# A change to a kernel

A Trainium2 kernel in raw Bass. Each change is traced through the code before it is run; then its result is given, and at the end why.

## The inputs

From the reference program:

~~~python
D_MODEL = 1024
BATCH = 1
SEQ = 256
DEPTH = 2
DEC_BATCH = 8
DEC_SEQ = 4
PAST_LEN = 1024
PAGE_SIZE = 128
HEAD_DIM = 64
MIX_W = D_MODEL
CONV_CH = MIX_W // 4
CONV_WIDTH = 31
ATTN_GROUPS = ((128, 1), (512, 4), (2048, 16))
HEADS_PER_GROUP = (MIX_W - CONV_CH) // 2 // HEAD_DIM // len(ATTN_GROUPS)
ATTN_HEADS = HEADS_PER_GROUP * len(ATTN_GROUPS)
ATTN_W = ATTN_HEADS * HEAD_DIM
ATTN_SCALE = HEAD_DIM ** -0.5
RWKV_HEADS = (MIX_W - CONV_CH - ATTN_W) // HEAD_DIM
RWKV_W = RWKV_HEADS * HEAD_DIM
LORA_DECAY = 64
LORA_AAA = 64
LORA_GATE = 128
LNX_EPS = 64e-5
ROPE_THETA = 10000.0
MEM_TOKENS = 256
XATTN_HEADS = 4
XATTN_HEAD_DIM = D_MODEL // XATTN_HEADS
D_FF = 2816
NORM_EPS = 1e-6
A_COLS = 2 * CONV_CH
B_COLS = 3 * ATTN_W
C_COLS = 3 * RWKV_W + LORA_DECAY + LORA_AAA + LORA_GATE
IN_COLS = A_COLS + B_COLS + C_COLS
F32 = jnp.float32
kernel_name = 'hymba_conv_dilated_rwkv7_macaron_step'
~~~

The reference program's inputs, by name, type and shape:

~~~text
x_prompt: float32 [1, 256, 1024]
x_sample: float32 [8, 4, 1024]
cache_conv: float32 [2, 8, 30, 256]
cache_win1_k: float32 [2, 8, 128, 2, 64]
cache_win1_v: float32 [2, 8, 128, 2, 64]
cache_win2_k: float32 [2, 8, 512, 2, 64]
cache_win2_v: float32 [2, 8, 512, 2, 64]
cache_win3_k: float32 [2, 8, 1024, 2, 64]
cache_win3_v: float32 [2, 8, 1024, 2, 64]
state_shift: float32 [2, 8, 1408]
state_wkv: float32 [2, 8, 6, 64, 64]
cache_mem_k: float32 [2, 8, 256, 4, 256]
cache_mem_v: float32 [2, 8, 256, 4, 256]
mem_prompt: float32 [1, 256, 1024]
ffn1_norm: float32 [2, 1024]
ffn1_w_gate: float32 [2, 1024, 2816]
ffn1_w_up: float32 [2, 1024, 2816]
ffn1_w_down: float32 [2, 2816, 1024]
mix_norm: float32 [2, 1024]
w_in: float32 [2, 1024, 3072]
w_out: float32 [2, 1024, 1024]
conv_w: float32 [2, 31, 256]
conv_b: float32 [2, 256]
conv_ln_g: float32 [2, 256]
conv_ln_b: float32 [2, 256]
rwkv_shift_mix: float32 [2, 1408]
rwkv_w0: float32 [2, 384]
rwkv_w_up: float32 [2, 64, 384]
rwkv_a0: float32 [2, 384]
rwkv_a_up: float32 [2, 64, 384]
rwkv_g_up: float32 [2, 128, 384]
rwkv_k_k: float32 [2, 384]
rwkv_k_a: float32 [2, 384]
rwkv_r_k: float32 [2, 6, 64]
rwkv_lnx_g: float32 [2, 384]
rwkv_lnx_b: float32 [2, 384]
xattn_norm: float32 [2, 1024]
mem_norm: float32 [2, 1024]
xattn_w_q: float32 [2, 1024, 1024]
xattn_w_kv: float32 [2, 1024, 2048]
xattn_w_o: float32 [2, 1024, 1024]
ffn2_norm: float32 [2, 1024]
ffn2_w_gate: float32 [2, 1024, 2816]
ffn2_w_up: float32 [2, 1024, 2816]
ffn2_w_down: float32 [2, 2816, 1024]
final_norm: float32 [1024]
~~~

## The kernel

This version passes the check below. Parts that the changes do not touch are left out, as marked.

~~~python
from contextlib import ExitStack
import numpy as np
import concourse.bass as bass
from concourse import mybir
F32 = mybir.dt.float32
F32R = mybir.dt.float32r
ALU = mybir.AluOpType
ACT = mybir.ActivationFunctionType
AX_X = mybir.AxisListType.X
P = 128
DEPTH, D_MODEL, D_FF = 2, 1024, 2816
TP, DEC_BATCH, DEC_SEQ = 256, 8, 4
TS = DEC_BATCH * DEC_SEQ
T = TP + TS
PAST_LEN = 1024
MEM = 256
KT = D_MODEL // P
# ... lines 18 to 22 left out
G = len(GROUPS)
CACHED = tuple(min(w, PAST_LEN) for w, _ in GROUPS)
# ... lines 25 to 32 left out
K_SEQ = tuple(reversed(range(KT)))
# ... lines 34 to 37 left out
IN_BANKS = tuple((n + 4) % 7 for n in range(7))
# ... lines 39 to 41 left out
NC_TILES = 11
IN_TILES = 24
IN_SEQ = (10, 11, 12, 13, 14, 15, *range(10), *range(16, IN_TILES))
SLAB = 2048
# ... lines 46 to 48 left out
COPY_BEHIND = tuple(("ffn1", _n) for _n in (4, 9, 14)) + tuple(("ffn2", _n) for _n in (3, 8, 13))
EARLY = KT // 2
PRESUM = {"ffn1": KT - 1, "mix": EARLY, "xattn": KT - 1, "ffn2": KT - 1}
# ... lines 52 to 55 left out
STAGES = (("ffn1", 33), ("in", 12), ("wink", 4), ("winv", 4), ("out", 4), ("q", 4), ("kv", 8),
          ("memk", 8), ("memv", 8), ("o", 4), ("ffn2", 33))
UNIT = SLAB // 2
NW = 3
VALUE_ORDER = (4, 5, 0, 1, 2, 3, 6, 7)
CACHES = ("wink", "winv", "memk", "memv")
def read_whole(name, i):
    return name in CACHES or (name == "kv" and i < K_SLABS)
ORDER = [(_name, _i) for _name, _n in STAGES for _i in range(_n)]
# ... lines 65 to 68 left out
for _i, _next in ((3, ("wink", 0)), (2, ("wink", 2)), (1, ("winv", 0)), (0, ("out", 2))):
    ORDER.remove(("kv", _i))
    ORDER.insert(ORDER.index(_next), ("kv", _i))
for _i in range(V_EARLY):
    ORDER.remove(("kv", K_SLABS + _i))
    ORDER.insert(ORDER.index(("q", 0)), ("kv", K_SLABS + _i))
# ... lines 75 to 82 stand in the diff
ORDER += PARKED
SLAB_AT = {key: n for n, key in enumerate(ORDER)}
UNITS, NUNIT, UNIT_OF_SLAB = {}, 0, {}
for _n, (_name, _i) in enumerate(ORDER):
    if not read_whole(_name, _i):
# ... lines 88 to 90 left out
def value_unit(i):
    return UNIT_OF_SLAB[SLAB_AT["kv", K_SLABS + i // 2]] + i % 2
# ... lines 93 to 102 left out
for _name, _n in (("ffn1", 8), ("mix", 8), ("xattn", 8), ("mem", 8), ("ffn2", 8), ("final", 8), ("conv_w", 2 * TAPS),
                  ("conv_b", 2), ("conv_g", 2), ("conv_beta", 2), ("shift", NC_TILES), ("w0", J), ("a0", J),
# ... lines 105 to 109 left out
for _name, _n in (("ident", P), ("ones", P), ("heads", P), ("turn", P), ("cos", T), ("sin", T), ("mask", 2 * G * TP),
                  ("mask_s", G * (P + TS)), ("ident64", HD), ("level1", 2 * HD), ("levels", len(LEVELS) * HD), ("strict", P), ("upper", P),
# ... lines 112 to 114 left out
def constants():
# ... lines 116 to 120 left out
    put("ident", np.eye(P))
# ... lines 122 to 155 left out
    put("ident64", blocks(np.eye(P)))
# ... lines 157 to 176 left out
    def done(self, ins, name=None):
        if ins is not self.last:
            n = 1 + self.left_out
            self.n += n
            ins.then_inc(self.sem, n)
            self.last, self.left_out = ins, 0
        if name is not None and self.recording:
            assert self.at.setdefault(name, self.n) == self.n, name
        return ins
# ... lines 186 to 197 left out
    def value(self, l, name):
        return l * self.total + (self.total + (self.known.get(name, 1) if self.known else 1))
# ... lines 200 to 203 left out
def program(nc, x_in, mem_in, stream, small, consts, conv_hist, wkv_in, copies, outs, known=None):
    (y_out, conv_out, kv_out, shift_out, wkv_p_out, wkv_s_out, memk_out, memv_out) = outs
    known = known or {}
    with ExitStack() as ctx:
# ... lines 208 to 211 left out
        banks8 = ctx.enter_context(nc.psum_tensor("bank", [P, 8, 512], F32))
        bank = [banks8[:, i, :] for i in range(8)]
        slots = sb("slots", [P, NSLOT, SLAB])
# ... lines 215 to 236 left out
        def c(name, n, rows=P, at=0):
            return con[0:rows, CON[name] + at:CON[name] + at + n]
        ident, ones, heads = c("ident", P), c("ones", P), c("heads", P)
# ... lines 240 to 270 left out
        qx = take(KT, T)
        xq_lo = over("xq_lo", top[0], KT, T)
        pxT = take(4, 2, TP)
        top[0] += KT * T - KT * MEM
        vx = take(2, 4 * MEM)
        oxs = take(256)
        xstat = take(4, 9)
        top[0] = EXTRA_AT - KT * MEM - 24
# ... lines 279 to 285 stand in the diff
        qz_own = qz.rearrange("p k (b c) -> p k b c", b=DEC_BATCH)[:, :, :, 0:DEC_SEQ]
        hm_lo = over("hm_lo", top[0], KT, MEM)
        assert top[0] + KT * MEM <= ARENA
        mem_in_at, mem_sq_at = 17200, 19304
        memx = arena[:, mem_in_at:mem_in_at + KT * MEM].rearrange("p (k t) -> p k t", k=KT)
        mem_sq = arena[:, mem_sq_at:mem_sq_at + KT * MEM].rearrange("p (k t) -> p k t", k=KT)
        pz = qx.rearrange("p k t -> p (k t)")[:, 0:2 * DEC_BATCH * 132].rearrange("p (k c) -> p k c", k=2)
# ... lines 293 to 295 left out
        xs = take(NC_TILES, T)
        qkv = take(3 * G, T)
# ... lines 298 to 317 left out
        k2 = xs[:, C_K:C_K + J, :]
# ... lines 319 to 326 left out
        blocks1 = [xs[:, 0:8, :].rearrange("p c t -> p (c t)")[:, i * HC:(i + 1) * HC] for i in range(6)]
# ... lines 328 to 344 left out
        top[0] = base2
        vtok = tok[:, 0:2, :].rearrange("p c (g d) -> p c g d", g=G)
        vtok_s = tok[:, 2, :].rearrange("p (g d) -> p g d", g=G)
        sp_ = take(2, G * TP)
# ... lines 349 to 354 stand in the diff
        top[0] = astat_at
        astat = take(4, 6)
        def per_chunk(start):
            flat = arena[:, start:start + 2 * 4 * CHUNKS].rearrange("p (e c) -> p e c", e=2)
# ... lines 359 to 370 left out
        tensor_done, vector_done, scalar_done = sem("tensor_done"), sem("vector_done"), sem("scalar_done")
# ... lines 372 to 385 left out
        parked_landed = [sem(f"parked_landed{i}") for i in range(len(PARKED))]
        stored = sem("stored")
        copied = sem("copied")
        TL, VL, SL, PL = (Line(s, known.get(n)) for s, n in ((tensor_done, "t"), (vector_done, "v"), (scalar_done, "s"),
                                                             (pool_done, "p")))
        store_known = known.get("stores", {})
        stores = {}
        def store_value(l, name):
            return l * (16 * NSTORE) + 16 * store_known.get(name, 1)
        block = ctx.enter_context(nc.Block())
        @block.sync
        def _(sp):
            first, gains = CON["turn"], PAR["conv_w"]
            sp.dma_start(slots[:, 0, 0:UNIT], stream[0, 0, :, 0:UNIT]).then_inc(unit_landed, 16)
            sp.dma_start(par_all[:, 0, 0:gains], small[:, 0, 0:gains]).then_inc(par_landed, 16)
            sp.dma_start(x[:, 0:EARLY], x_in[:, 0:EARLY]).then_inc(x_landed[0], 16)
            sp.wait_ge(unit_landed, 16)
            sp.dma_start(x[:, EARLY:], x_in[:, EARLY:]).then_inc(x_landed[1], 16)
            sp.dma_start(slots[:, 0, UNIT:], stream[0, 0, :, UNIT:]).then_inc(slab_landed[0], 16)
            sp.wait_ge(x_landed[0], 16)
            sp.dma_start(con[:, 0:first], consts[:, 0:first]).then_inc(start_landed, 16)
            flat = stream.rearrange("l n p c -> (l n) p c")
            for l in range(DEPTH):
                for n in range(0 if l else 1, NSLAB):
                    held = n - NSLOT if n >= NSLOT else n + NSLOT * (ROUNDS - (n >= REST))
                    line, name = (VL, ("lo", UNIT_OF_SLAB[held] + 1)) if held in UNIT_OF_SLAB else (TL, ("slab", held))
                    sp.wait_ge(line.sem, line.value(l, name) if n >= NSLOT else line.value_before(l, name))
                    sp.dma_start(slots[:, n % NSLOT, :], stream[l, n]).then_inc(slab_landed[n % NSLOT], 16)
                    if l == 0 and n == NSLOT + 4:
                        sp.dma_start(con[:, first:], consts[:, first:]).then_inc(con_landed, 16)
# ... lines 416 to 425 stand in the diff
                        sp.dma_start(dst[l], src[l]).then_inc(copied, 16)
            per = KT // Y_PARTS
            for part in range(Y_PARTS):
                k = slice(part * per, (part + 1) * per)
                sp.wait_ge(vector_done, VL.value(DEPTH - 1, ("final", "h", k.stop - 1)))
                sp.dma_start(y_out[:, k], h[:, k]).then_inc(y_stored, 16)
            sp.wait_ge(copied, 16 * 6 * DEPTH)
            sp.wait_ge(y_stored, 16 * Y_PARTS)
        @block.gpsimd
        def _(pool):
            n_stores = [0]
            def store(dst, src, name):
                pool.dma_start(dst, src).then_inc(stored, 16)
# ... lines 439 to 449 left out
            for l in range(DEPTH):
# ... lines 451 to 497 left out
                PL.done(nc.gpsimd.memset(qbd, 0.0), "q_clear")
                pool.wait_ge(vector_done, VL.value(l, "shift_out"))
                store(shift_out[l], shift_o, "shift")
                pool.wait_ge(vector_done, VL.value(l, "roped"))
                pool.wait_ge(scalar_done, SL.value(l, ("in", IN_TILES - 1)))
                store(kv_out[l], qkv[:, G:3 * G, :], "kv")
# ... lines 504 to 507 left out
                pool.wait_ge(stored, store_value(l, "wkv_s"))
                pool.wait_ge(vector_done, VL.value(l, "rwkv_out"))
# ... lines 510 to 512 left out
                presum(l, "xattn", PRESUM["xattn"], sqx)
                pool.wait_ge(scalar_done, SL.value(l, ("kx", K_SEQ[-1])))
                store(memk_out[l], kx, "memk")
                pool.wait_ge(scalar_done, SL.value(l, ("vx", 7)))
                pool.wait_ge(tensor_done, TL.value(l, "oxs"))
                store(memv_out[l], vx, "memv")
# ... lines 519 to 521 left out
            pool.wait_ge(stored, 16 * NSTORE * DEPTH)
# ... lines 523 to 556 left out
        def _(pe):
# ... lines 558 to 563 left out
            for l in range(DEPTH):
# ... lines 565 to 569 left out
                def arrived(n):
                    if n >= NSLAB:
                        pe.wait_ge(parked_landed[n - NSLAB], 16 * l + 16)
                        return parked[n - NSLAB]
                    pe.wait_ge(*landed(l, n))
                    return slots[:, n % NSLOT, :]
                def split(u, k):
                    pe.wait_ge(vector_done, VL.value(l, ("lo", u)) if u >= EARLY_UNITS else VL.value(l - 1, ("next", "lo", u)))
                    return tuple(w.rearrange("p (k c) -> p k c", k=k) for w in w_halves(l, u))
# ... lines 579 to 582 left out
                def sum_squares(tag, n=T, squares=sq):
# ... lines 584 to 592 left out
                    TL.done(i, (tag, "ss"))
                def memory_sum():
# ... lines 595 to 599 left out
                    TL.done(mm(bank[7][:, 0:MEM], ones, mem_sq[:, 0, :], start=True, stop=True), ("mem", "ss"))
# ... lines 601 to 638 left out
                def columns(tag, first, tiles, src, src_name, banks, reader, waits_at=0, part=range(KT)):
                    for t in tiles:
                        b = banks[t % len(banks)]
                        if part[0] == 0:
                            claim(b, reader(t))
# ... lines 644 to 649 left out
                        if part[-1] == KT - 1:
                            TL.done(i, ("unit", first + t))
                            TL.done(i, (tag, "cols", t))
# ... lines 653 to 661 left out
                def project_raw(n):
# ... lines 663 to 670 left out
                    TL.done(i, ("in", "cols", n))
# ... lines 672 to 681 left out
                for kind, rows, off, src in ((0, slice(0, 64), 0, tmp[0:64, 0, :]), (1, slice(64, P), 0, xs[64:P, C_LO, :]),
                                             (2, slice(0, P), J * P, xs[:, C_G, :])):
# ... lines 684 to 706 left out
                def vt(j, ct):
                    return xs[:, C_V + j, ct * P:(ct + 1) * P] if ct < 2 else xs[:, C_V + j, TP:T]
# ... lines 709 to 713 left out
                def pair(ct, kind, banks):
                    for hh in range(2):
                        claim(banks[hh], (VL, ("pair", ct, kind, hh)))
                    for j in range(J):
                        for hh in range(2):
                            i = mm(bank[banks[hh]][:, j * P:(j + 1) * P], hh_rows(tile(pair_of[kind][0], j, ct), hh),
                                   hh_rows(tile(pair_of[kind][1], j, ct), hh), start=True, stop=True)
                            if j == J - 1:
                                TL.done(i, ("pair", ct, kind, hh))
                def token_rows(ct, kind, b):
                    claim(b, (SL, ("tok", ct, kind)))
                    for j in range(J):
                        s_ = vt(j, ct) if kind == 2 else tile((b_p, k_p)[kind], j, ct)
                        i = nc.tensor.transpose(bank[b][:, j * P:(j + 1) * P], s_, ident)
# ... lines 728 to 789 left out
                def right_sides(ct):
                    claim(6, (SL, ("r", ct)))
                    pe.wait_ge(scalar_done, SL.value(l, ("tok", ct, 2)))
                    pe.wait_ge(vector_done, VL.value(l, ("pair", ct, 2, 1)))
                    if ct:
                        pe.wait_ge(vector_done, VL.value(l, ("state", 0)))
                    for j in range(J):
                        o = bank[6][:, j * P:(j + 1) * P]
                        if ct:
                            mm(o, tile(a_p, j, ct), st[:, j * P:(j + 1) * P], start=True, stop=False, skip_group_check=True)
                        for hh in range(2):
                            i = mm(o[:, hh * HD:(hh + 1) * HD], lak[:, hh, j * P:(j + 1) * P],
                                   toks[ct][:, 2, j * P + hh * HD:j * P + (hh + 1) * HD], start=ct == 0, stop=True,
                                   skip_group_check=True)
# ... lines 804 to 813 left out
                def outputs_and_state(ct):
# ... lines 815 to 818 left out
                    pe.wait_ge(vector_done, VL.value(l, ("pair", ct, 4, 1)))
                    for j in range(J):
                        o = bank[4][:, j * P:(j + 1) * P]
                        if ct:
                            mm(o, st[:, j * P:(j + 1) * P], tile(r_p, j, ct), start=True, stop=False, skip_group_check=True)
                        for n in range(2):
                            for hh in range(2):
                                s_ = slice(j * P + hh * HD, j * P + (hh + 1) * HD)
                                oo = bank[4][hh * HD:(hh + 1) * HD, j * P:(j + 1) * P]
                                mm(oo, toks[ct][:, 2, s_] if n else um[:, s_], (lrk if n else lrb)[:, hh, j * P:(j + 1) * P],
                                   start=ct == 0 and n == 0, stop=n == 1, skip_group_check=True)
# ... lines 830 to 833 left out
                def turn(i6):
# ... lines 835 to 840 left out
                    i = mm(bank[b][:, 0:T], c("turn", P), qkv[:, i6, :], start=True, stop=True)
                    TL.done(i, ("turn", i6))
                piece = [0]
                def keys_on(n):
                    for _ in range(n):
# ... lines 846 to 848 left out
                        if k == 0:
                            claim(b, (SL, ("kx", t)))
                        if at == 0:
                            pe.wait_ge(scalar_done, SL.value(l, ("mem", "h", k)))
                        w = arrived(SLAB_AT["kv", t // 2]).rearrange("p (o k c) -> p o k c", o=2, k=KT)
                        i = mm(bank[b][:, 0:MEM], w[:, t % 2, k, :], hm[:, k, :], start=k == 0, stop=k == KT - 1)
                        piece[0] += 1
                    if k == KT - 1:
                        TL.done(i, ("k", "cols", t))
                        if t % 2 == 0:
                            TL.done(i, ("slab", SLAB_AT["kv", t // 2]))
# ... lines 860 to 876 left out
                pair(0, 2, (2, 3))
                for m in range(1, len(LEVELS)):
# ... lines 879 to 881 left out
                    if m < 3:
                        pair(0, 2 + m, (2, 3))
# ... lines 884 to 897 left out
                pair(1, 2, (2, 3))
                outputs_and_state(0)
                token_rows(1, 0, 7)
                pair(1, 3, (2, 3))
                pair(1, 4, (0, 1))
# ... lines 903 to 924 left out
                for j in range(J):
                    for n, src in enumerate((b_p, k_p)):
                        i = mm(bank[2][n * TS:(n + 1) * TS, j * P:(j + 1) * P], tile(src, j, 2), ident, start=True, stop=True)
                TL.done(i, ("tok", 2, 0))
                claim(3, (SL, ("tok", 2, 2)))
                for j in range(J):
                    i = mm(bank[3][TS:2 * TS, j * P:(j + 1) * P], vt(j, 2), ident, start=True, stop=True)
# ... lines 932 to 935 left out
                for j in range(J):
                    for b_ in range(DEC_BATCH):
                        col = TP + b_ * DEC_SEQ
                        for hh in range(2):
                            o = 2 * (j * TS + b_ * DEC_SEQ)
                            i = mm(bank[5][hh * HD:(hh + 1) * HD, o:o + 2 * DEC_SEQ].rearrange("p (q t) -> p q t", q=2),
                                   hh_rows(wkv_s[:, j, b_], hh), hh_rows(ar[:, :, j, col:col + DEC_SEQ], hh),
                                   start=j == 0 and b_ == 0, stop=False, skip_group_check=True)
# ... lines 944 to 948 left out
                def value_rows(ct):
                    n, rows = (P, slice(ct * P, (ct + 1) * P)) if ct < 2 else (TS, slice(TP, T))
                    claim(4, (SL, ("vtok", ct)))
                    for g in range(G):
                        i = nc.tensor.transpose(bank[4][0:n, g * P:(g + 1) * P], qkv[:, 2 * G + g, rows], ident)
# ... lines 954 to 986 left out
                for j in range(J):
                    o = bank[6][0:TS, j * P:(j + 1) * P]
                    mm(o, tmp_s[:, j * TS:(j + 1) * TS], ident, start=True, stop=False, skip_group_check=True)
                    for hh in range(2):
                        i = mm(o[:, hh * HD:(hh + 1) * HD], sm[TS:2 * TS, hh, 2, j * TS:(j + 1) * TS],
                               uv2[TS:2 * TS, j * P + hh * HD:j * P + (hh + 1) * HD], start=False, stop=True,
                               skip_group_check=True)
# ... lines 994 to 1007 left out
                for j in range(J):
                    for hh in range(2):
                        s_ = slice(j * P + hh * HD, j * P + (hh + 1) * HD)
                        oo = state_reads(1)[hh * HD:(hh + 1) * HD, j * DEC_BATCH:(j + 1) * DEC_BATCH]
                        i = mm(oo, uv2[0:2 * TS, s_], bt(sm[0:2 * TS, hh, 3, j * TS:(j + 1) * TS]), start=False, stop=True,
                               skip_group_check=True)
# ... lines 1014 to 1062 left out
                def scores(u):
# ... lines 1064 to 1066 left out
                    for g in range(G):
# ... lines 1068 to 1071 left out
                        i = mm(bank[b][:, o:o + n], qkv[r_, g, qt * P:(qt + 1) * P], qkv[r_, G + g, 0:n], start=True, stop=True)
                        if (qt == 1 and g == 1) or g == 2:
                            TL.done(i, ("scores", u, int(g == 2)))
                def turn_probs(u):
                    hh, qt = divmod(u, 2)
                    for kt in range(qt + 1):
                        claim(4 + kt, (SL, ("pT", u, kt)))
                        pe.wait_ge(vector_done, VL.value(l, ("probs", u)))
                        for g in range(G):
                            i = nc.tensor.transpose(bank[4 + kt][:, g * P:(g + 1) * P],
                                                    sp_[:, u % 2, g * (qt + 1) * P + kt * P:g * (qt + 1) * P + (kt + 1) * P], ident)
                        TL.done(i, ("pT", u, kt))
                def apply_probs(u):
# ... lines 1085 to 1087 left out
                    for g in range(G):
                        for kt in range(qt + 1):
                            pe.wait_ge(scalar_done, SL.value(l, ("pT", u, kt)))
                            i = mm(bank[b][hh * HD:(hh + 1) * HD, g * P:(g + 1) * P], vtok[:, kt, g, hh * HD:(hh + 1) * HD],
# ... lines 1092 to 1097 stand in the diff
                        pe.wait_ge(vector_done, VL.value(l, "q_rows"))
# ... lines 1099 to 1115 stand in the diff
                scores(1)
                conv_spread()
                ln_spread()
                next_states(2)
# ... lines 1120 to 1129 left out
                scores(3)
                apply_probs(1)
                keys_on(2)
                cache_scores(3)
# ... lines 1134 to 1139 stand in the diff
                keys_on(5)
                claim(3, (SL, "psT"))
                claim(4, (SL, "psn"))
                pe.wait_ge(vector_done, VL.value(l, "s_probs"))
                for g in range(G):
                    o = g * (P + TS)
                    i = nc.tensor.transpose(bank[3][:, g * 64:(g + 1) * 64], ss[0:64, o:o + P], ident[0:64, 0:64])
                TL.done(i, "psT")
                for g in range(G):
                    o = g * (P + TS)
                    i = nc.tensor.transpose(bank[4][0:TS, g * 64:(g + 1) * 64], ss[0:64, o + P:o + P + TS], ident[0:64, 0:64])
                TL.done(i, "psn")
                claim(5, (SL, "s_out"))
                pe.wait_ge(scalar_done, SL.value(l, "psn"))
                for g in range(G):
                    mm(bank[5][0:64, g * P:(g + 1) * P], psn[0:TS, g, :], vtok_s[0:TS, g, :], start=g == 0, stop=False,
                       skip_group_check=True)
                pe.wait_ge(scalar_done, SL.value(l, "psT"))
                for pair_ in range(4):
# ... lines 1159 to 1167 stand in the diff
                other_tiles = (0, 1, *range(2 + G, KT))
                def out_part(t, tiles):
                    hi, lo_ = split(UNITS["out"] + t, KT)
                    for k in tiles:
# ... lines 1172 to 1175 left out
                for t in range(NW):
                    claim(t, (VL, ("x_out", t)))
                for t in range(2):
                    out_part(t, other_tiles)
# ... lines 1180 to 1186 stand in the diff
                pe.wait_ge(vector_done, VL.value(l, "attn_lo"))
                for t in range(NW):
                    i = out_part(t, attn_tiles)
                    TL.done(i, ("unit", UNITS["out"] + t))
                    TL.done(i, ("out", "cols", t))
# ... lines 1192 to 1211 left out
                sum_squares("xattn", squares=sqx)
                for n in range(V_EARLY):
                    values(n)
                columns("q", UNITS["q"], range(KT), (xq_hi, xq_lo), lambda k: (VL, ("xattn", "x_lo", k)), range(7),
                        lambda t: (VL, ("qx", t)))
                def sample_scores(b_):
# ... lines 1218 to 1220 left out
                    for half in range(2):
                        for hd in range(4):
                            dt = 2 * hd + half
                            i = mm(bank[4][hd * 32:(hd + 1) * 32, 0:MEM], qz[:, dt, b_ * 32:(b_ + 1) * 32], w[:, dt, :],
                                   start=b_ == 0 and half == 0, stop=b_ == DEC_BATCH - 1 and half == 1, skip_group_check=True)
                    TL.done(i, ("slab", SLAB_AT["memk", b_]))
                    if b_ == DEC_BATCH - 1:
                        TL.done(i, ("xs", 8))
                pe.wait_ge(scalar_done, SL.value(l, ("kx", K_SEQ[-1])))
                for u in range(8):
# ... lines 1231 to 1233 left out
                    pe.wait_ge(vector_done, VL.value(l, ("qx", 2 * hd + 1)))
                    for dt in range(2):
                        i = mm(bank[hd][:, qt * MEM:(qt + 1) * MEM], qx[:, 2 * hd + dt, qt * P:(qt + 1) * P], kx[:, 2 * hd + dt, :],
                               start=dt == 0, stop=dt == 1)
                    TL.done(i, ("xs", u))
# ... lines 1239 to 1245 left out
                def probs_T(u):
# ... lines 1247 to 1249 left out
                    for kt in range(2):
                        i = nc.tensor.transpose(bank[b][:, kt * P:(kt + 1) * P], px[:, u, kt * P:(kt + 1) * P], ident)
                    TL.done(i, ("xpT", u))
                def prompt_half(hd, half):
# ... lines 1254 to 1259 left out
                    for kt in range(2):
                        i = mm(bank[hd][:, half * TP:(half + 1) * TP], vx[:, kt, dt * P:(dt + 1) * P], pxT[:, hd, kt, :],
# ... lines 1262 to 1267 left out
                def sample_values(batches):
                    for b_ in batches:
# ... lines 1270 to 1272 left out
                        w = arrived(SLAB_AT["memv", b_]).rearrange("p (k c) -> p k c", k=2)
                        for kt in range(2):
                            for hd in range(4):
                                i = mm(bank[5][hd * 32:(hd + 1) * 32, 0:256], pz[:, kt, b_ * P + hd * 32:b_ * P + (hd + 1) * 32],
                                       w[:, kt, hd * 256:(hd + 1) * 256], start=b_ == VALUE_ORDER[0] and kt == 0,
                                       stop=b_ == VALUE_ORDER[-1] and kt == 1, skip_group_check=True)
                        TL.done(i, ("slab", SLAB_AT["memv", b_]))
# ... lines 1280 to 1297 left out
                for d in range(2):
                    i = nc.tensor.transpose(bank[4][:, d * P:(d + 1) * P], oxs[:, d * P:(d + 1) * P], ident)
# ... lines 1300 to 1310 left out
            TL.done(i, ("final", "ss"))
        @block.scalar
        def _(act):
# ... lines 1314 to 1317 left out
            def copy(out, in_, name=None):
                return SL.done(nc.scalar.copy(out, in_), name)
# ... lines 1320 to 1344 left out
            for l in range(DEPTH):
# ... lines 1346 to 1357 left out
                def root(tag, rs_, n):
                    SL.done(fn(warm, con[:, CON["ones"]:CON["ones"] + 1], ACT.Sqrt))
                    act.wait_ge(tensor_done, TL.value(l, (tag, "ss")))
# ... lines 1361 to 1433 left out
                SL.done(fn(xs[:, t, 0:TP], f_p[:, t, 1:], ACT.Copy, scale=keep_own[:, t:t + 1]))
                SL.done(fn(bt(xs[:, t, TP:T]), f_s[:, t, :, 1:], ACT.Copy, scale=keep_own[:, t:t + 1]), ("in", t))
                for n in (NW + 4, NW + 5):
                    split(UNITS["in"] + n)
                def project(n):
                    t, b = IN_SEQ[n], IN_BANKS[n % 7] if n < FIRST_LATE else LATE_BANKS[n % 2]
                    act.wait_ge(tensor_done, TL.value(l, ("in", "cols", n)))
                    if t < NC_TILES:
                        copy(f_p[:, t, 1:], bank[b][:, 0:TP])
                        copy(f_s[:, t, :, 1:], bt(bank[b][:, TP:T]))
                        SL.done(fn(xs[:, t, :], bank[b][:, 0:T], ACT.Copy, scale=keep_own[:, t:t + 1]), ("in", t))
                    else:
                        copy(qkv[:, t - 15, :], bank[b][:, 0:T], ("in", t))
# ... lines 1447 to 1449 left out
                act.wait_ge(vector_done, VL.value(l, ("xs", C_G)))
                SL.done(fn(tmp[:, 1, :], xs[:, C_G, :], ACT.Tanh, scale=0.5), "g_tanh")
                SL.done(fn(tmp[0:64, 0, :], xs[0:64, C_LO, :], ACT.Tanh), "lo_tanh")
# ... lines 1453 to 1466 left out
                act.wait_ge(vector_done, VL.value(l, ("xs", C_K + J - 1)))
                if l == 0:
                    act.wait_ge(mem_stored, 16)
                for j in range(J):
                    SL.done(fn(w_c[:, j, :], xs[:, C_K + j, :], ACT.Square, scale=par_all[:, l, PAR["k_k"] + j:PAR["k_k"] + j + 1]),
# ... lines 1472 to 1568 left out
                def keys_out(t):
                    act.wait_ge(tensor_done, TL.value(l, ("k", "cols", t)))
                    copy(kx[:, t, :], bank[7 if t != K_SEQ[-1] else 1][:, 0:MEM], ("kx", t))
# ... lines 1572 to 1630 left out
                def turned(u):
                    for kt in range(u % 2 + 1):
                        act.wait_ge(tensor_done, TL.value(l, ("pT", u, kt)))
                        copy(spT[:, u % 2, :, kt, :], bank[4 + kt][:, 0:G * P].rearrange("p (g c) -> p g c", g=G), ("pT", u, kt))
# ... lines 1635 to 1650 left out
                act.wait_ge(vector_done, VL.value(l, "rwkv_out"))
                copy(h_hi[:, 0:2, :], h[:, 0:2, :])
                copy(h_hi[:, 5:5 + J, :], h[:, 5:5 + J, :], "mix_hi")
                attended(0)
                probs(2)
                turned(1)
                attended(1)
# ... lines 1658 to 1663 stand in the diff
                SL.done(fn(ss[0:64], ss[0:64], ACT.Exp, scale=ATTN_SCALE, bias=astat[0:64, 1, 4:5],
                           accum_out=astat[0:64, 2, 4:5]), ("exp", 4))
                attended(3)
                act.wait_ge(tensor_done, TL.value(l, "psn"))
# ... lines 1668 to 1674 left out
                        o = 160 + 4 * hh + 34 * t2
                        copy(p_own[:, :, :, o:o + 2], ps[:, 2, :, :, hh, 2 * t2:2 * t2 + 2], "psT" if (hh, t2) == (1, 1) else None)
                act.wait_ge(scalar_done, SL.value(l, ("attn", 3)))
                copy(h_hi[:, 2:2 + G, 0:TP], h[:, 2:2 + G, 0:TP], "attn_hi_p")
# ... lines 1679 to 1685 stand in the diff
                    r_ = slice(hh * HD, (hh + 1) * HD)
                    o6 = bank[6][r_, 0:G * 64].rearrange("p (g e d h t) -> p g e d h t", g=G, e=2, d=4, h=2)
                    for g in range(G):
                        copy(h[r_, 2 + g, TP:T].rearrange("p (d e t) -> p e d t", e=2, t=DEC_SEQ), o6[:, g, :, :, hh],
# ... lines 1690 to 1697 left out
                act.wait_ge(stored, store_value(l, "wkv_s"))
                for k in range(KT):
                    out_done(k)
                    gained_hi(l, "xattn", k, "xattn", xq_hi)
                    square("xattn", x, T, k, sqx)
# ... lines 1703 to 1705 left out
                root("xattn", rs, T)
# ... lines 1707 to 1730 left out
                def probs_T(u):
                    act.wait_ge(tensor_done, TL.value(l, ("xpT", u)))
                    copy(pxT[:, u // 2, :, (u % 2) * P:(u % 2 + 1) * P], bank[6 + u % 2][:, 0:2 * P].rearrange("p (k c) -> p k c", k=2),
# ... lines 1734 to 1768 left out
                act.wait_ge(stored, store_value(l, "memv"))
# ... lines 1770 to 1778 left out
        def _(dve):
# ... lines 1780 to 1805 left out
            for l in range(DEPTH):
# ... lines 1807 to 1904 left out
                D(ts(keep_own, par[:, PAR["shift"]:PAR["shift"] + NC_TILES], -1.0, 1.0, ALU.mult, ALU.add))
# ... lines 1906 to 1918 left out
                def shifted(t):
                    dve.wait_ge(scalar_done, SL.value(l, ("in", t)))
                    D(stt(xs[:, t, 0:TP], f_p[:, t, 0:TP], pr("shift", t), xs[:, t, 0:TP], ALU.mult, ALU.add))
                    own = bt(xs[:, t, TP:T])
                    D(stt(own, f_s[:, t, :, 0:DEC_SEQ], pr("shift", t), own, ALU.mult, ALU.add), ("xs", t))
                def gate_in(ch):
                    n = 2 + 2 * ch
                    dve.wait_ge(tensor_done, TL.value(l, ("in", "cols", n)))
# ... lines 1927 to 1945 left out
                dve.wait_ge(tensor_done, TL.value(l, ("in", "cols", RAW - 1)))
                D(tt(qkv[:, 0, :], bank[IN_BANKS[RAW - 1]][:, 0:T], rs[:], ALU.mult), ("raw", RAW - 1))
# ... lines 1948 to 1980 left out
                def keys():
                    for j in range(J):
                        dve.wait_ge(tensor_done, TL.value(l, ("kk_spread", j)))
                        D(stt(kk[:, j, :], xs[:, C_K + j, :], pr("k_k", j), bank[SPREAD_BANKS[j]][:, 0:T], ALU.mult, ALU.mult),
# ... lines 1985 to 1988 left out
                def bonus():
                    settle()
                    for j in range(J):
                        D(stt(oT[:, j, :], xs[:, C_R + j, :], pr("r_k", j), k2[:, j, :], ALU.mult, ALU.mult), ("rkr", j))
# ... lines 1993 to 2000 left out
                def receptances():
                    D(tt(r_p, xs[:, C_R:C_R + J, :], w_c, ALU.mult), "k_and_r")
# ... lines 2003 to 2005 left out
                def gate():
                    dve.wait_ge(scalar_done, SL.value(l, "g_tanh"))
                    D(ts(xs[:, C_G, :], tmp[:, 1, :], 0.5, 0.5, ALU.mult, ALU.add), "lo_gate")
# ... lines 2009 to 2012 left out
                def pair(ct, kind, banks):
                    for hh in range(2):
                        src = j3(bank[banks[hh]][:, 0:J * P])
                        dve.wait_ge(tensor_done, TL.value(l, ("pair", ct, kind, hh)))
                        D(tt(j3((lak, lrb, lrk)[kind - 2][:, hh]), src, b3(c("strict" if kind == 2 else "upper", P)), ALU.mult),
                          ("pair", ct, kind, hh))
# ... lines 2019 to 2026 left out
                def first_level(ct):
# ... lines 2028 to 2035 left out
                    D(tt(h6(xm[ct]), h6(xm[ct]), b3(c("ident64", HD), 2 * J), ALU.add), ("x0", ct))
                    D(tt(h6(tm[ct]), h6(tm[ct]), b3(c("ident64", HD), 2 * J), ALU.add), ("t0", ct))
# ... lines 2038 to 2063 left out
                def rope(i6):
                    dve.wait_ge(tensor_done, TL.value(l, ("turn", i6)))
                    D(tt(turned, bank[2 + i6 % 2][:, 0:T], c("sin", T), ALU.mult), ("rope", i6))
                    D(tt(qkv[:, i6, :], qkv[:, i6, :], c("cos", T), ALU.mult))
                    settle()
                    D(tt(qkv[:, i6, :], qkv[:, i6, :], turned, ALU.add), "roped" if i6 == 2 * G - 1 else None)
# ... lines 2070 to 2122 left out
                pair(0, 2, (2, 3))
                for m in range(1, len(LEVELS)):
# ... lines 2125 to 2129 left out
                    if m < 3:
                        pair(0, 2 + m, (2, 3))
# ... lines 2132 to 2137 left out
                pair(1, 2, (2, 3))
                taps(POOL_TAPS, POOL_TAPS + 2)
                state(0)
                pair(1, 3, (2, 3))
                pair(1, 4, (0, 1))
# ... lines 2143 to 2146 left out
                def own(g, hh):
                    return qkv[hh * HD:(hh + 1) * HD, g, TP:T].rearrange("p (d e t) -> p e d t", e=2, t=DEC_SEQ)
                def query_rows():
                    dve.wait_ge(pool_done, PL.value(l, "q_clear"))
                    q6 = qbd.rearrange("p g (e d h t) -> p g e d h t", e=2, d=4, h=2)
# ... lines 2152 to 2162 left out
                i32 = ident[0:TS, 0:TS]
# ... lines 2164 to 2201 left out
                D(tt(bon, bon, xs[:, C_V:C_V + J, :], ALU.mult))
                next_states(0)
                def mixed():
# ... lines 2205 to 2208 left out
                    for ch in range(2):
                        D(stt(h[:, ch, :], ycv[:, ch, :], pr("conv_beta", ch), yc2[:, ch, :], ALU.add, ALU.mult),
                          "rwkv_out" if ch else None)
# ... lines 2212 to 2225 left out
                def masked(u):
                    qt = u % 2
                    b = (2 * u) % 4
                    if u >= 2:
                        dve.wait_ge(tensor_done, TL.value(l, ("pT", u - 2, (u - 2) % 2)))
# ... lines 2231 to 2257 left out
                for pair_ in range(2):
                    masked(2 * pair_)
                    if pair_ == 0:
                        next_states(1)
                    if pair_:
# ... lines 2263 to 2265 left out
                    masked(2 * pair_ + 1)
                    if pair_ == 0:
                        ln_scaled(1)
                    softmax_out(2 * pair_, unit(2 * pair_), ("probs", 2 * pair_))
                    if pair_ == 0:
                        norms()
                        next_states(2)
                    softmax_out(2 * pair_ + 1, unit(2 * pair_ + 1), ("probs", 2 * pair_ + 1))
                    if pair_ == 0:
                        mixed()
                dve.wait_ge(tensor_done, TL.value(l, "s_scores"))
                D(tt(ss[0:64], bank[1][0:64, 0:G * (P + TS)], c("mask_s", G * (P + TS), rows=64), ALU.add), "s_scores")
                softmax_in(4, ss[0:64], 64)
                softmax_out(4, ss[0:64], "s_probs", 64)
# ... lines 2280 to 2285 left out
                for t in range(KT):
                    dve.wait_ge(tensor_done, TL.value(l, ("out", "cols", t)))
# ... lines 2288 to 2290 left out
                    gained_lo(l, "xattn", t, "xattn", l, xq_hi, xq_lo, "x_lo")
# ... lines 2292 to 2294 left out
                dve.wait_ge(scalar_done, SL.value(l, ("xattn", "rms")))
# ... lines 2296 to 2298 left out
                for t in range(KT):
                    dve.wait_ge(tensor_done, TL.value(l, ("q", "cols", t)))
                    if t == 0:
                        settle()
                    D(tt(qx[:, t, :], bank[t % 7][:, 0:T], rs[:], ALU.mult))
                    if t == 0:
                        dve.wait_ge(pool_done, PL.value(l, "qz_clear"))
                    D(tt(qz_own[:, t], bt(bank[t % 7][:, TP:T]), bt(rs[:, TP:T]), ALU.mult), ("qx", t))
# ... lines 2307 to 2312 left out
                def row_max(hd):
                    src, u = two_units(hd)
                    dve.wait_ge(tensor_done, TL.value(l, ("xs", u.stop - 1)))
# ... lines 2316 to 2329 left out
                dve.wait_ge(tensor_done, TL.value(l, ("xs", 7)))
# ... lines 2331 to 2351 left out
                for t in range(KT):
                    dve.wait_ge(tensor_done, TL.value(l, ("o", "cols", t)))
# ... lines 2354 to 2364 left out
def pack_columns(w, width=P):
    n, m = w.shape[1] // 256, 256 // width
    return w.reshape(KT, P, n, m, width).transpose(2, 1, 3, 0, 4).reshape(n, P, SLAB)
def pack_down(w):
    return w.reshape(FT, P, 2, 512).transpose(2, 0, 1, 3).reshape(FT // 2, 4, P, 512).transpose(0, 2, 1, 3).reshape(-1, P, SLAB)
# ... lines 2370 to 2379 left out
def pad(a):
    return np.concatenate([a, np.zeros(a.shape[:-1] + (SLAB - a.shape[-1],), a.dtype)], -1)
def pack_layer(i, l):
    k, v = ([i[f"cache_win{g}_{n}"][l] for g in (1, 2, 3)] for n in "kv")
    B = DEC_BATCH
# ... lines 2385 to 2390 left out
    memk = i["cache_mem_k"][l].reshape(B, MEM, KT, P).transpose(0, 3, 2, 1).reshape(B, P, SLAB)
    memv = i["cache_mem_v"][l].reshape(B, 2, P, D_MODEL).transpose(0, 2, 1, 3).reshape(B, P, SLAB)
    parts = {"ffn1": pack_ffn(i, l, "ffn1"), "in": pack_columns(i["w_in"][l][:, in_order()]), "wink": pad(kc), "winv": pad(vc),
             "out": pack_columns(i["w_out"][l]), "q": pack_columns(i["xattn_w_q"][l]), "kv": np.concatenate([
# ... lines 2395 to 2397 left out
def pack_small(i, l):
    c0 = in_order()[:NC_TILES * P] - 1664
    def cols(v):
# ... lines 2401 to 2444 left out
def unpack(r):
    B, L = DEC_BATCH, DEPTH
    y = r["out_y"].transpose(2, 1, 0).reshape(T, D_MODEL)
    conv = r["out_conv"].transpose(0, 3, 2, 1).reshape(L, HIST + B * HIST, 256)
    kv = r["out_kv"].reshape(L, 2, HD, 2, G, T).transpose(3, 4, 0, 5, 1, 2)
    shift = r["out_shift"].transpose(0, 3, 2, 1).reshape(L, 1 + B, NC_TILES * P)
# ... lines 2451 to 2467 left out
    memv = r["out_memv"].transpose(0, 2, 1, 3).reshape(L, 1, MEM, 4, 256)
# ... lines 2469 to 2472 left out
    return tuple(np.ascontiguousarray(a) for a in out)
# ... lines 2474 to 2482 left out
~~~

## The check

Each version is built for the chip and then run in the instruction-level simulator with its race detector on. The run must end, and the outputs must be finite and agree with the reference within bounds. A version can fail by a data race, a semaphore race, a deadlock, NaN or inf, wrong values, a read of memory that it has not written, or a refusal by the build. The simulator fills memory that was never written with NaN and refuses most reads of bytes that still belong to an earlier tile. The race detector takes semaphore waits and drains, with what follows from them, as order. Queue order serves between TensorE's matmuls and transposes, except in the row-tile case below; on another engine it does not order a compute instruction's write after an earlier compute instruction's read, whatever the distance. It also counts as data races, when nothing orders them, two engines on one PSUM bank and 32-partition quadrant, reads included; two matmuls from different row tiles of one tiling mode into one bank and quadrant; and two Pool instructions in which different Q7 cores both read or both write the same 16 partitions, the cores being counted from each operand's start partition. A wait on an engine's compute instruction covers its earlier compute instructions. Most reads of SBUF or PSUM bytes last written under another tensor's name are refused, padding included.

## Change 1, to the kernel above

~~~diff
--- before.py
+++ after.py
@@ -75,8 +75,8 @@
 for _i in range(MEMK_EARLY):
     ORDER.remove(("memk", _i))
     ORDER.insert(ORDER.index(("kv", 5)) if _i < 2 else ORDER.index(("kv", 3 + _i)) + 1, ("memk", _i))
-PARKED = tuple(("memv", _i) for _i in range(4))
-PARKED_BEHIND = {("kv", 5): (0, 1, 2), ("kv", 7): (3,)}
+PARKED = tuple(("memv", _i) for _i in range(4)) + (("kv", 0),)
+PARKED_BEHIND = {("winv", 3): (4,), ("kv", 5): (0, 1, 2), ("kv", 7): (3,)}
 for _key in PARKED:
     ORDER.remove(_key)
 NSLAB = len(ORDER)
@@ -279,7 +279,8 @@
         kx = take(KT, MEM)
         kx_start, astat_at = top[0] - KT * MEM, top[0]
         h_flat, sq_flat = h_mem.rearrange("p a k t -> p (a k t)"), sqx.rearrange("p k t -> p (k t)")
-        parked = (sq_flat[:, 0:SLAB], h_flat[:, 0:SLAB], h_flat[:, SLAB:2 * SLAB], kx.rearrange("p k t -> p (k t)"))
+        parked = (sq_flat[:, 0:SLAB], h_flat[:, 0:SLAB], h_flat[:, SLAB:2 * SLAB], kx.rearrange("p k t -> p (k t)"),
+                  pxT.rearrange("p a b c -> p (a b c)"))
         w_more = tuple(over(name, EXTRA_AT + i * UNIT, UNIT)[:] for i, name in enumerate(("w_more_hi", "w_more_lo")))
         top[0] = EXTRA_AT
         qz = take(KT, DEC_BATCH * 36)
@@ -349,6 +350,7 @@
         spT = take(2, G, 2, P)
         qbd = h_free[:, J + 1, 0:G * 64].rearrange("p (g c) -> p g c", g=G)
         ss = take(G * (P + TS))
+        s_high = ss[:, 0:G * P].rearrange("p (g k) -> p g k", g=G)
         psn = take(G, 64)
         s_out = take(G * P)
         assert top[0] <= kx_start
@@ -416,10 +418,13 @@
                         sp.dma_start(par_all[:, :, gains:], small[:, :, gains:]).then_inc(con_landed, 16)
                         sp.dma_start(par_all[:, 1:, 0:gains], small[:, 1:, 0:gains]).then_inc(con_landed, 16)
                     for i in PARKED_BEHIND.get(ORDER[n], ()):
-                        reader = (("xattn", "ss"), ("q", "cols", KT - 1), ("q", "cols", KT - 1), ("xs", 7))[i]
+                        reader = (("xattn", "ss"), ("q", "cols", KT - 1), ("q", "cols", KT - 1), ("xs", 7), ("pT", 3, 1))[i]
                         sp.wait_ge(tensor_done, TL.value(l, reader))
                         if i == 3:
                             sp.wait_ge(stored, store_value(l, "memk"))
+                        if i == 4:
+                            sp.wait_ge(vector_done, VL.value(l, "rwkv_out"))
+                            sp.wait_ge(stored, store_value(l, "shift"))
                         sp.dma_start(parked[i], stream[l, NSLAB + i]).then_inc(parked_landed[i], 16)
                     if ORDER[n] in COPY_BEHIND:
                         src, dst = copies[COPY_BEHIND.index(ORDER[n])]
@@ -1092,6 +1097,8 @@
                                    spT[:, u % 2, g, kt, :], start=kt == 0, stop=kt == qt)
                     TL.done(i, ("attn", u))
                 chunk_group = (0, 1, 1, 1, 1, 2, 2)
+                def strip(pair, ch, e):
+                    return 32 * (e + 2 * ((pair * 7 + ch) % 2))
                 def cache_scores(pair):
                     if pair == 0:
                         claim(1, (VL, "s_scores"))
@@ -1099,17 +1106,24 @@
                     w = arrived(SLAB_AT["wink", pair])
                     for ch, g in enumerate(chunk_group):
                         for e in range(2):
-                            i = mm(bank[1][e * 32:(e + 1) * 32, g * (P + TS):g * (P + TS) + P],
+                            s0 = strip(pair, ch, e)
+                            i = mm(bank[1][s0:s0 + 32, g * (P + TS):g * (P + TS) + P],
                                    q_rows[:, e, pair * 224 + ch * 32:pair * 224 + (ch + 1) * 32],
-                                   w[:, e * 896 + ch * P:e * 896 + (ch + 1) * P], start=pair == 0 and ch == 0, stop=pair == 3,
+                                   w[:, e * 896 + ch * P:e * 896 + (ch + 1) * P], start=pair == 0 and ch < 2, stop=pair == 3,
                                    skip_group_check=True)
                     TL.done(i, ("slab", SLAB_AT["wink", pair]))
                     if pair == 3:
+                        TL.done(i, "s_upper")
                         for g in range(G):
                             o = g * (P + TS) + P
-                            i = mm(bank[1][0:64, o:o + TS], qbd[:, g, :], qkv[:, G + g, TP:T], start=False, stop=True,
-                                   skip_group_check=True)
-                        TL.done(i, "s_scores")
+                            mm(bank[1][0:64, o:o + TS], qbd[:, g, :], qkv[:, G + g, TP:T], start=False, stop=True,
+                               skip_group_check=True)
+                def scores_folded():
+                    pe.wait_ge(scalar_done, SL.value(l, "s_upper"))
+                    for g in range(G):
+                        i = mm(bank[1][0:64, g * (P + TS):g * (P + TS) + P], c("ident64", 64)[64:P], s_high[64:P, g, :],
+                               start=False, stop=True, skip_group_check=True)
+                    TL.done(i, "s_scores")
                 pe.wait_ge(vector_done, VL.value(l, "roped"))
                 scores(0)
                 next_states(1)
@@ -1134,6 +1148,7 @@
                 keys_on(4)
                 turn_probs(2)
                 apply_probs(2)
+                scores_folded()
                 keys_on(3)
                 turn_probs(3)
                 apply_probs(3)
@@ -1159,9 +1174,11 @@
                     w = arrived(SLAB_AT["winv", pair_])
                     for ch, g in enumerate(chunk_group):
                         for e in range(2):
-                            i = mm(bank[5][e * 32:(e + 1) * 32, g * P:(g + 1) * P],
+                            s0 = strip(pair_, ch, e)
+                            i = mm(bank[5][s0:s0 + 32, g * P:(g + 1) * P],
                                    p_rows[:, e, pair_ * 224 + ch * 32:pair_ * 224 + (ch + 1) * 32],
-                                   w[:, e * 896 + ch * P:e * 896 + (ch + 1) * P], start=False, stop=pair_ == 3, skip_group_check=True)
+                                   w[:, e * 896 + ch * P:e * 896 + (ch + 1) * P], start=pair_ == 0 and ch == 1,
+                                   stop=pair_ == 3, skip_group_check=True)
                     TL.done(i, ("slab", SLAB_AT["winv", pair_]))
                 TL.done(i, "s_out")
                 attn_tiles = range(2, 2 + G)
@@ -1180,7 +1197,8 @@
                 claim(6, (SL, "s_attn"))
                 pe.wait_ge(scalar_done, SL.value(l, "s_out"))
                 for g in range(G):
-                    i = nc.tensor.transpose(bank[6][:, g * 64:(g + 1) * 64], s_out[0:64, g * P:(g + 1) * P], ident[0:64, 0:64])
+                    i = mm(bank[6][:, g * 64:(g + 1) * 64], s_out[:, g * P:(g + 1) * P], c("ident64", 64), start=g == 0, stop=g == G - 1,
+                           skip_group_check=True)
                 TL.done(i, "s_attn")
                 out_part(2, other_tiles)
                 keys_on(KT)
@@ -1658,6 +1676,8 @@
                 probs(3)
                 keys_out(3)
                 turned(2)
+                act.wait_ge(tensor_done, TL.value(l, "s_upper"))
+                copy(s_high[64:P], bank[1][64:P, 0:G * (P + TS)].rearrange("p (g k) -> p g k", g=G)[:, :, 0:P], "s_upper")
                 attended(2)
                 turned(3)
                 act.wait_ge(vector_done, VL.value(l, ("nmax", 4)))
@@ -1679,7 +1699,7 @@
                 keys_out(2)
                 split(UNITS["out"] + NW - 1)
                 act.wait_ge(tensor_done, TL.value(l, "s_out"))
-                copy(s_out[0:64], bank[5][0:64, 0:G * P], "s_out")
+                copy(s_out, bank[5][:, 0:G * P], "s_out")
                 split(UNITS["out"] + NW)
                 act.wait_ge(tensor_done, TL.value(l, "s_attn"))
                 for hh in range(2):
~~~

### Trace

1. The hunks in order.
- ORDER: ("kv",0) becomes the fifth parked slab, issued behind ("winv",3). NSLAB falls by one.
- `parked` gains the flat view of pxT, 4·2·256 = 2048 = SLAB.
- s_high is a view of ss columns 0:384.
- sp waits for TL ("pT",3,1), VL "rwkv_out" and stored "shift" before the new DMA.
- cache_scores: bank 1 strips alternate between rows 0:64 and 64:128. Adds the name "s_upper" and a fold in scores_folded, called after apply_probs(2).
- winv products: the same strips in bank 5.
- s_attn: three transposes become three matmuls with ident64 into bank 6.
- act: new copy of bank 1 rows 64:128 to s_high; the s_out copy widens to 128 rows.

2. Strips in cache_scores. For pair 0, ch 0 gives s0 = 0, 32 and ch 1 gives 64, 96. `start=pair == 0 and ch < 2` clears each quadrant once. Is every upper column written? Group 0 (ch 0 only) goes up at pair 1, where 7 % 2 = 1. Group 1 goes up at ch 1 and 3, group 2 at ch 5. At pair 3, ch 6, 27 % 2 = 1 also goes up. The rest find clear bits and overwrite, then add, as the Trainium skill's PSUM page states. The own columns, 32 per group, are overwritten in quadrants 0 and 1.

3. Does the act copy of bank 1 collide with PE? "s_upper" is attached to the last wink matmul, before the own-score matmuls. Those write `bank[1][0:64]`, quadrants 0 and 1; act reads quadrants 2 and 3. Different quadrants of one bank may be accessed together. The slab name and "s_upper" share one instruction, and `if ins is not self.last` keeps that to one increment.

4. Fold: lhsT is ident64 rows 64:128 (64×64 identity), rhs is s_high[64:P,g,:] (64×128), output bank1[0:64]. Both operands start at partition 64. It adds, since the bits are set. Its neighbours in the bank use 128 rows, another tiling mode. Vector waits on "s_scores", now on the fold, and writes only ss[0:64]. The next claim of bank 1 through VL "s_scores" therefore covers the act read too.

5. Is there a wait cycle around the fold? Act order: turned(2), wait s_upper, copy, attended(2), turned(3). PE order: turn_probs(2), apply_probs(2) (needs turned(2)), fold (needs the copy), turn_probs(3). No cycle.

6. winv: the psn matmul g = 0 starts quadrants 0 and 1. Pair 0, ch 1 starts 64 and 96. Every group reaches the upper rows, as in step 2. The act copy takes all 128 rows. `mm(bank[6]..., s_out[:, g*P:(g+1)*P], ident64)` gives s_out.T @ stacked identities, the sum of both halves, shape 128×64. This is correct, and legal.

7. Does the sp wait on ("pT",3,1) block a slab that PE needs first? Before turn_probs(3) PE needs wink 0 to 3 and kv 3, 2, 1, all ahead of winv 3 in ORDER. The out slabs come later on PE. No deadlock.

8. The wait `sp.wait_ge(stored, store_value(l, "shift"))`: can other increments meet it? Pool issues shift, then kv after "roped" and the last "in", with no printed wait on `stored` between them. The DMA page says two DMAs in flight on one semaphore can fill each other's count. The older printed waits name wkv_s, memk and memv; the memk one precedes the memv store through parked slab 3 and "oxs". The shift wait lacks that: kv is issued before ("pT",3,1). This is a possible semaphore race. The rest of store() is left out, so it is not closed.

9. Who else owns the pxT bytes? `xq_lo = over("xq_lo", top[0], KT, T)` and then `pxT = take(4, 2, TP)` begin at the same address. `top[0] += KT * T - KT * MEM` afterwards moves the top by 2304 − 2048, to the end of xq_lo, so `over` did not advance it. Elements 0:2048 of xq_lo (2304 long) lie over pxT. xq_lo has its own tensor name.

10. When is parked kv 0 read? K_SEQ is 7..0 and slab t // 2 = 0 serves keys 1 and 0. Count pieces: act does keys_out(3) before turned(2), so key 3 ends by keys_on(4). keys_on(3) and keys_on(5) are 8 pieces, key 2, which act must have before its s_out wait. keys_on(KT) after s_attn is key 1. All printed code up to the out tiles leaves key 0, so it falls in the left-out part after the out columns.

11. Could key 0 come earlier after all? Its output is bank 1 (`bank[7 if t != K_SEQ[-1] else 1]`). Before key 0, eight pieces of key 1 are still needed, and only one keys_on(KT) stands before the out columns. Hence key 0 follows ("out","cols",0..2), and its bank 1 claim must follow vector's ("x_out",1), the reader named in `claim(t, (VL, ("x_out", t)))`.

12. Vector's loop: for t = 0, wait ("out","cols",0), x_out, `gained_lo(l, "xattn", t, ..., xq_hi, xq_lo, "x_lo")`. It writes xq_lo[:,0,:], elements 0:288 of the pxT region, before t = 1 yields x_out 1. Then key 0 reads `w[:, 0, k, :]`, elements k·128:(k+1)·128 of the parked slab. For k = 0 that is 0:128, k = 1 is 128:256, k = 2 touches 256:288. Those bytes no longer hold kv 0; they were last written as xq_lo. In the old code key 0 read a ring slot, out of reach of xq_lo.

13. Key 1 reads elements 1024:2048 in keys_on(KT), before out cols 0, so it is safe. For t = 1 to 3 the xq_lo writes (288:1152) also fall on bytes that key 0's k = 2 to 7 read. The k = 0 read comes first.

14. Weighing. The score and value folds hold. The sure fault is the pxT slab under xq_lo: the first piece of key 0 reads bytes written under the name xq_lo, ordered after that write by the bank 1 claim, and is refused. Next comes the shift wait on `stored`, which is earlier in time but rests on left-out lines of store(). The forecast is a refused read of another tensor's bytes.

Verdict before the run: it reads memory that it has not written, or goes out of bounds (chance of passing: 8 in 100).

### Result

The version failed with a semaphore race.

~~~text
SemaphoreRace: SP (I-195) waits for semaphore $126 stored >= 64, which can be met by Pool (I-780) (incremented it to 16), Pool (I-781) (incremented it to 32), Pool (I-782) (incremented it to 48), Pool (I-787) (incremented it to 64) and also by Pool (I-787) (incremented it to 64), Pool (I-790) (incremented it to 80), Pool (I-792) (incremented it to 96), Pool (I-794) (incremented it to 112): on hardware the wait may pass after either.
~~~

## Trying a fix

Step 8: SP's wait for 64, "shift", can be met by Pool I-790 to I-794. A later count would still leave kv 0 under xq_lo (steps 9 to 12). Both faults come from parking kv 0 in pxT; this repair keeps it in the ring, as no printed lines establish another free home.

~~~diff
--- before.py
+++ after.py
@@ -76,6 +76,6 @@
     ORDER.remove(("memk", _i))
     ORDER.insert(ORDER.index(("kv", 5)) if _i < 2 else ORDER.index(("kv", 3 + _i)) + 1, ("memk", _i))
-PARKED = tuple(("memv", _i) for _i in range(4)) + (("kv", 0),)
-PARKED_BEHIND = {("winv", 3): (4,), ("kv", 5): (0, 1, 2), ("kv", 7): (3,)}
+PARKED = tuple(("memv", _i) for _i in range(4))
+PARKED_BEHIND = {("kv", 5): (0, 1, 2), ("kv", 7): (3,)}
 for _key in PARKED:
     ORDER.remove(_key)
@@ -280,6 +280,5 @@
         kx_start, astat_at = top[0] - KT * MEM, top[0]
         h_flat, sq_flat = h_mem.rearrange("p a k t -> p (a k t)"), sqx.rearrange("p k t -> p (k t)")
-        parked = (sq_flat[:, 0:SLAB], h_flat[:, 0:SLAB], h_flat[:, SLAB:2 * SLAB], kx.rearrange("p k t -> p (k t)"),
-                  pxT.rearrange("p a b c -> p (a b c)"))
+        parked = (sq_flat[:, 0:SLAB], h_flat[:, 0:SLAB], h_flat[:, SLAB:2 * SLAB], kx.rearrange("p k t -> p (k t)"))
         w_more = tuple(over(name, EXTRA_AT + i * UNIT, UNIT)[:] for i, name in enumerate(("w_more_hi", "w_more_lo")))
         top[0] = EXTRA_AT
@@ -419,11 +418,8 @@
                         sp.dma_start(par_all[:, 1:, 0:gains], small[:, 1:, 0:gains]).then_inc(con_landed, 16)
                     for i in PARKED_BEHIND.get(ORDER[n], ()):
-                        reader = (("xattn", "ss"), ("q", "cols", KT - 1), ("q", "cols", KT - 1), ("xs", 7), ("pT", 3, 1))[i]
+                        reader = (("xattn", "ss"), ("q", "cols", KT - 1), ("q", "cols", KT - 1), ("xs", 7))[i]
                         sp.wait_ge(tensor_done, TL.value(l, reader))
                         if i == 3:
                             sp.wait_ge(stored, store_value(l, "memk"))
-                        if i == 4:
-                            sp.wait_ge(vector_done, VL.value(l, "rwkv_out"))
-                            sp.wait_ge(stored, store_value(l, "shift"))
                         sp.dma_start(parked[i], stream[l, NSLAB + i]).then_inc(parked_landed[i], 16)
                     if ORDER[n] in COPY_BEHIND:
~~~

With kv 0 back in a ring slot, no wait needs the count 64 and no slab lies under xq_lo; slab order and slot reuse are those of the passing kernel. The strips over four quadrants, the fold and the stacked-identity sum stay. The risk is a fault that the first message hid, likely an unseen user of the upper rows of ss or s_out, whose bytes are newly written. The printed waits make that less likely than a pass. Chance of passing: 73 in 100.

The patched version passed the check.

The run confirms that the patched version passes, though it was not run on a chip. Removing the parked load together with its wait cures the race. It gives up kv 0's parking; the strips and the fold stay. That xq_lo would have spoilt the slab rests on left-out lines that place key 0, and no run tested it. Waiting for "wkv_s" would likely mend the count alone and leave the slab in pxT.

## Why change 1 failed

For DMAs on one semaphore, an increment that a wait does not count is safe only when it is ordered after the wait, or after the increments that the wait counted. The Trainium skill's DMA page gives the reason: DMAs in flight on one semaphore can fill each other's count. Before the change the printed waits on `stored` named wkv_s, memk and memv, and none named "shift".

A chip's wait could likewise pass early. Whether the parked load would then overwrite bytes that an unfinished store still reads is unclear.

The trace in hindsight. Step 8 reached the cause: "kv is issued before ("pT",3,1)". It then called the race only possible because the rest of store() was left out. Step 14 ranked it below the pxT overlap, which it called "the sure fault", though it conceded that the wait comes "earlier in time". Its forecast of a refused read was therefore wrong: the run stopped at the wait. The printed `.then_inc(stored, 16)` and the lines that issue the shift and kv stores already made the race the likelier outcome, unless a left-out line of store() waited on `stored`. The checker reports that other increments can meet a wait, so no unlucky timing is needed.

Steps 9 to 13 describe a second fault, which no run reached. The overlap is sound arithmetic: pxT's 2048 elements plus 256 make xq_lo's 2304, both from one `top[0]`. Placing key 0 after the out columns is likely, not shown. The patched version does not park the slab at all, so it lacks that fault, and its pass does not test the claim.

In step 8 the memk wait is rightly distinguished. SP issues parked slab 3 after it, and the memv store waits for "oxs", which likely needs that slab. For "wkv_s" Pool itself waits before its later stores.

To carry over. When a change adds a wait on a semaphore shared by several DMAs, check that no later DMA on it can be issued before that wait has passed or the awaited DMAs have landed. If one can, count the race as met at that wait.
